# A change to a kernel

A Trainium2 kernel in Tile. Each change is traced through the code before it is run; then its result is given, and at the end why.

## The inputs

From the reference program:

~~~python
D_MODEL = 2048
BATCH = 1
SEQ = 512
DEPTH = 1
N_META = 16
BLOCK_Q = 128
SB_HEADS = 8
SB_HEAD_DIM = 128
SB_WIDTH = SB_HEADS * SB_HEAD_DIM
DIFF_HEADS = 8
DIFF_QK_DIM = 64
DIFF_V_DIM = 2 * DIFF_QK_DIM
DIFF_QK_WIDTH = DIFF_HEADS * 2 * DIFF_QK_DIM
DIFF_WIDTH = DIFF_HEADS * DIFF_V_DIM
MIX_WIDTH = SB_WIDTH + DIFF_WIDTH
IN_SIZES = (SB_WIDTH, SB_WIDTH, SB_WIDTH, SB_WIDTH,
            DIFF_QK_WIDTH, DIFF_QK_WIDTH, DIFF_WIDTH, DIFF_WIDTH)
IN_WIDTH = 4 * SB_WIDTH + 2 * DIFF_QK_WIDTH + 2 * DIFF_WIDTH
ROPE_THETA = 500000.0
ROT_DIM = DIFF_QK_DIM // 4
RMS_EPS = 1e-6
SUBLN_EPS = 1e-5
kernel_name = "hybrid_stickbreak_diffattn_layer"
_drawn_inputs = setup_inputs
def setup_inputs(seed: int = 0) -> dict:
    key = jax.random.key(seed)
    ks = jax.random.split(key, 13)
    f32 = jnp.float32
    x = jax.random.normal(ks[0], (BATCH, SEQ, D_MODEL), f32)
    meta = jax.random.normal(ks[1], (N_META, D_MODEL), f32)
    norm_w = 1.0 + 0.02 * jax.random.normal(ks[2], (DEPTH, D_MODEL), f32)
    w_in = jax.random.normal(ks[3], (DEPTH, D_MODEL, IN_WIDTH), f32) * D_MODEL ** -0.5
    q_norm_w = 1.0 + 0.02 * jax.random.normal(ks[4], (DEPTH, DIFF_QK_DIM), f32)
    k_norm_w = 1.0 + 0.02 * jax.random.normal(ks[5], (DEPTH, DIFF_QK_DIM), f32)
    lambda_q1 = 0.1 * jax.random.normal(ks[6], (DEPTH, DIFF_QK_DIM), f32)
    lambda_k1 = 0.1 * jax.random.normal(ks[7], (DEPTH, DIFF_QK_DIM), f32)
    lambda_q2 = 0.1 * jax.random.normal(ks[8], (DEPTH, DIFF_QK_DIM), f32)
    lambda_k2 = 0.1 * jax.random.normal(ks[9], (DEPTH, DIFF_QK_DIM), f32)
    subln_w = 1.0 + 0.02 * jax.random.normal(ks[10], (DEPTH, DIFF_V_DIM), f32)
    w_out = jax.random.normal(ks[11], (DEPTH, MIX_WIDTH, D_MODEL), f32) * MIX_WIDTH ** -0.5
    return {"x": x, "meta": meta, "norm_w": norm_w, "w_in": w_in,
            "q_norm_w": q_norm_w, "k_norm_w": k_norm_w,
            "lambda_q1": lambda_q1, "lambda_k1": lambda_k1,
            "lambda_q2": lambda_q2, "lambda_k2": lambda_k2,
            "subln_w": subln_w, "w_out": w_out}
def setup_inputs(seed=0):
    import zlib
    import numpy as np
    out = dict(_drawn_inputs(seed))
    spreads = {}
    factors = {'norm_w': 3.761,
     'q_norm_w': 8.0,
     'k_norm_w': 8.0,
     'lambda_q1': 6.971,
     'lambda_k2': 8.0,
     'subln_w': 22.897}
    for name, (base, spread) in spreads.items():
        noise = np.random.default_rng([zlib.crc32(name.encode()), seed]).standard_normal(out[name].shape)
        drawn = base * np.exp(spread * noise) if base else spread * noise
        out[name] = __import__('jax').numpy.asarray(drawn.astype(out[name].dtype))
    for name, factor in factors.items():
        out[name] = (out[name] * factor).astype(out[name].dtype)
    return out
~~~

## The kernel

This version passes the check below. Parts that the changes do not touch are left out, as marked.

~~~python
import math
from contextlib import ExitStack
import numpy as np
import concourse.bacc as bacc
import concourse.bass as bass
import concourse.tile as tile
from concourse import mybir
from concourse.bass_utils import run_bass_kernel_spmd
F32 = mybir.dt.float32
F32R = mybir.dt.float32r
BF16 = mybir.dt.bfloat16
AF = mybir.ActivationFunctionType
ALU = mybir.AluOpType
AX = mybir.AxisListType
P = 128
META = 16
SEQ = 512
T = META + SEQ
QH = SEQ // 2
MH = META // 2
TH = QH + MH
KT = 16
NH = 8
NB = SEQ // P
NKB = 5
UK = 4
F = 8
NS = F // (2 * UK)
NSTD = (KT - F) // UK
EPS = 1e-6
SUB_EPS = 1e-5
NEG = -1.0e30
SB_SCALE = 1.0 / math.sqrt(128.0)
DF_SCALE = 1.0 / 8.0
LAM_INIT = 0.8 - 0.6 * math.exp(-0.3 * 0)
C_ID, C_MSB, C_MDF, C_BLK, C_ONE = 0, 128, 256, 384, 512
C_COS = 640
C_SIN = C_COS + T
C_COL = C_SIN + T
C_N = C_COL + 8
M_NW, M_QW, M_KW, M_SW, M_LAM = 0, 16, 17, 18, 19
M_N = 19 + 256
SHUF = [(j + 8) if j < 8 else (j - 8) if j < 16 else j for j in range(32)]
B11, B21, B22, T1, T2, T3, T4 = range(7)
def pairs():
    o = []
    for h in range(NH):
        o += [("d_kv", h, 40 + h, 48 + h), ("d_qg", h, 32 + h, 56 + h)]
        o += [("s_kv", h, 8 + h, 16 + h), ("s_qg", h, h, 24 + h)]
    return o
def mix_order():
    return [e for h in range(NH) for e in (8 + h, h)]
def units():
    u = [(0, F + UK * n) for n in range(NSTD)]
    for e in range(2):
        for half in range(2):
            u += [(e, half * (F // 2) + UK * j) for j in range(NS)]
    u += [(1, F + UK * n) for n in range(NSTD)]
    return u
NU = len(units())
GRP = 2
def build(nc, tc, ctx, hT, win, wout, xres, prm, cst, out):
    V, S, G, PE = nc.vector, nc.scalar, nc.gpsimd, nc.tensor
    hp = tc.high_priority
    cp = ctx.enter_context(tc.tile_pool(name="cp", bufs=1))
    up = ctx.enter_context(tc.tile_pool(name="up", bufs=1))
    wp = ctx.enter_context(tc.tile_pool(name="wp", bufs=1))
    ap_ = ctx.enter_context(tc.tile_pool(name="ap", bufs=1))
    ww = ctx.enter_context(tc.tile_pool(name="ww", bufs=1))
    sp = ctx.enter_context(tc.tile_pool(name="sp", bufs=1))
    pp = ctx.enter_context(tc.tile_pool(name="pp", bufs=2, space=bass.MemoryType.PSUM))
    dp = ctx.enter_context(tc.tile_pool(name="dp", bufs=1, space=bass.MemoryType.DRAM))
    def ps_at(name):
        return pp.tile([P, 1024], F32, tag="at", name=name)
    def ps_pj(name):
        return pp.tile([P, 512], F32, tag="pj", name=name, bufs=4)
    def st_tile(name):
        return ww.tile([P, T], F32, tag="st", name=name, bufs=5)
    def w1_tile(name, dt=F32):
        return ww.tile([P, T], dt, tag="w1", name=name, bufs=2)
    def w2_tile(name, dt=F32):
        return ww.tile([P, T], dt, tag="w2", name=name, bufs=1)
    def w3_tile(name, dt=F32):
        return ww.tile([P, T], dt, tag="w3", name=name, bufs=1)
    half = lambda t: t.rearrange("p (c n) -> p c n", c=2)
    def place(t, c, q):
        return [(t[:, META + c * QH:META + (c + 1) * QH], slice(0, QH))] + (
            [] if q else [(t[:, c * MH:(c + 1) * MH], slice(QH, TH))])
    half_ps = lambda t: t.rearrange("p (c n) -> p c n", c=2)[:, :, :TH]
    def split(hi, lo, src):
        S.activation(hi, src, AF.Copy)
        V.tensor_tensor(lo, src, hi.bitcast(F32), op=ALU.subtract)
    nc.scalar.preload_act_table_set("natural_log_exp_and_others")
    pr = cp.tile([P, M_LAM], F32, name="pr")
    nc.scalar.dma_start(pr, prm[:, :M_LAM])
    plan = pairs()
    raw = {}
    wops = {}
    def w_load(s, g):
        t = wp.tile([P, GRP, UK, P], F32, tag="wr", name=f"wr{s}_{g}", bufs=4)
        nc.sync.dma_start(t, win[s, g])
        for j in range(GRP):
            raw[s, GRP * g + j] = t[:, j]
    def w_split(src, nm):
        hi = wp.tile([P, UK, P], F32R, tag="wh", name=nm + "_h", bufs=5)
        lo = wp.tile([P, UK, P], F32R, tag="wl", name=nm + "_l", bufs=5)
        split(hi, lo, src)
        return hi, lo
    def w_raw(s, which):
        if which == "e1":
            return [raw[s, n] for n in range(NSTD)]
        if which == "e2":
            return [raw[s, NU - NSTD + n] for n in range(NSTD)]
        q = ("a11", "a12", "a21", "a22").index(which)
        return [raw[s, NSTD + q * NS + j] for j in range(NS)]
    def w_prep(s, which):
        if s >= len(plan):
            return
        E = V if s == 0 else G
        nm = f"w{s}{which}"
        with hp(offset=600):
            if which == "s1":
                src = [wp.tile([P, UK, P], F32, tag="ws", name=f"ws{s}_{j}", bufs=NS) for j in range(NS)]
                for t, x, y in zip(src, w_raw(s, "a21"), w_raw(s, "a22")):
                    E.tensor_tensor(t, x, y, op=ALU.add)
                raw[s, "s"] = src
            elif which == "s2":
                src = raw[s, "s"]
                for t, x in zip(src, w_raw(s, "a11")):
                    E.tensor_tensor(t, t, x, op=ALU.subtract)
            elif which == "s4":
                src = w_raw(s, "a12")
                for t, x in zip(src, raw[s, "s"]):
                    E.tensor_tensor(t, t, x, op=ALU.subtract)
            elif which == "s3":
                src = w_raw(s, "a21")
                for t, x in zip(src, w_raw(s, "a11")):
                    E.tensor_tensor(t, x, t, op=ALU.subtract)
            else:
                src = w_raw(s, which)
            wops[s, which] = [w_split(x, f"{nm}{j}") for j, x in enumerate(src)]
    us = {}
    ut = []
    hts = {}
    ht_tags = [(ww, "st")] * 5 + [(ww, "w1")] * 2 + [(ap_, "ath"), (ap_, "atl")] * 2 + [
        (sp, "vh"), (sp, "vl"), (ww, "w2"), (ww, "w3"), (ww, "bc")]
    ht_bufs = {"st": 5, "w1": 2, "ath": 2, "atl": 2}
    def h_load(k):
        pool, tag = ht_tags.pop(0)
        hts[k] = pool.tile([P, T], F32, tag=tag, name=f"ht{k}", bufs=ht_bufs.get(tag, 1))
        nc.sync.dma_start(hts[k], hT[k])
        return hts[k]
    nw = lambda k: pr[:, M_NW + k:M_NW + k + 1]
    t = wp.tile([P, GRP, UK, P], F32, tag="wr", name="wr0_0", bufs=4)
    for j in range(GRP):
# ... lines 156 to 159 left out
    for k in range(F, KT):
# ... lines 161 to 163 left out
        hi = up.tile([P, T], F32R, tag=f"uh{k}", name=f"uh{k}")
        lo = up.tile([P, T], F32R, tag=f"ul{k}", name=f"ul{k}")
        S.activation(hi, ht, AF.Copy, scale=nw(k))
        V.scalar_tensor_tensor(lo, ht, nw(k), hi.bitcast(F32), op0=ALU.mult, op1=ALU.subtract)
        us[k] = (hi, lo)
    w_prep(0, "e2")
    for k in range(F // 2):
        if k == 2:
            w_load(0, 1)
        h1, h2 = h_load(k), h_load(k + F // 2)
        pool, tag = ((ap_, "a"), (sp, "dk"), (sp, "sk"))[k % 3]
        x = pool.tile([P, 8, TH], F32, tag=tag, name=f"x{k}")
        S.activation(x[:, 1::-1], half(h1), AF.Copy, scale=nw(k))
        V.tensor_scalar(x[:, 2:4], half(h2), nw(k + F // 2), None, op0=ALU.mult)
        V.tensor_tensor(x[:, 4], x[:, 0], x[:, 1], op=ALU.subtract)
        V.tensor_tensor(x[:, 6], x[:, 3], x[:, 0], op=ALU.subtract)
        V.tensor_tensor(x[:, 5], x[:, 3], x[:, 4], op=ALU.subtract)
        V.tensor_tensor(x[:, 7], x[:, 2], x[:, 5], op=ALU.subtract)
        hi = up.tile([P, 7, TH], F32R, tag=f"uth{k}", name=f"uth{k}")
        lo = up.tile([P, 7, TH], F32R, tag=f"utl{k}", name=f"utl{k}")
        S.activation(hi, x[:, 1:8], AF.Copy)
        (G if k == 2 else V).tensor_tensor(lo, x[:, 1:8], hi.bitcast(F32), op=ALU.subtract)
        ut.append((hi, lo))
    for g in range(2, NU // GRP - 1):
        w_load(0, g)
    ident = cp.tile([P, P], F32, name="ident")
    nc.sync.dma_start(ident, cst[:, C_ID:C_ID + P])
    cos_t = cp.tile([P, T], F32, name="cos_t")
    sin_t = cp.tile([P, T], F32, name="sin_t")
    cols = cp.tile([P, 8], F32, name="cols")
# ... lines 194 to 199 left out
    idb = cp.tile([P, P], BF16, name="idb")
    V.tensor_copy(idb, ident)
    msb = cp.tile([P, P], BF16, name="msb")
    V.tensor_copy(msb, stage[:, C_MSB - P:C_MSB])
    mdf = cp.tile([P, P], BF16, name="mdf")
    V.tensor_copy(mdf, stage[:, C_MDF - P:C_MDF])
    ones_in = cp.tile([P, P], F32R, name="ones_in")
    V.tensor_scalar(ones_in, stage[:, C_ONE - P:C_ONE], 1.0 / 16.0, None, op0=ALU.mult)
    ones_t = cp.tile([P, 1], F32, name="ones_t")
    V.memset(ones_t, 1.0)
    mhalf = cp.tile([P, 2 * NKB], F32, name="mhalf")
    V.memset(mhalf, -0.5)
    accs = []
    order = list(range(F, KT)) + [k + j for k in range(F // 2) for j in (0, F // 2)]
    for j, k in enumerate(order):
        E = V if j == 15 else G
        if j < 2:
            t = (ww, sp)[j].tile([P, T], F32, tag=("sh", "dq0")[j], name=f"acc{j}")
# ... lines 218 to 223 left out
    V.tensor_tensor(acc, acc, accs[1], op=ALU.add)
# ... lines 225 to 227 left out
    V.tensor_tensor(accl, acc, acch.bitcast(F32), op=ALU.subtract)
    rstd = cp.tile([P, T], F32, name="rstd")
# ... lines 230 to 232 left out
        cs = slice(c * TH, (c + 1) * TH)
# ... lines 234 to 238 left out
        for dst, sl in place(ms, c, False):
            V.tensor_scalar(dst, msv[:, c, sl], EPS, None, op0=ALU.add)
    S.activation(t, ms, AF.Ln)
    S.activation(rstd, t, AF.Exp, scale=-0.5)
    G.tensor_tensor(t, rstd, rstd, op=ALU.mult)
    V.tensor_tensor(t, ms, t, op=ALU.mult)
    V.tensor_scalar(t, t, -0.5, 1.5, op0=ALU.mult, op1=ALU.add)
    V.tensor_tensor(rstd, rstd, t, op=ALU.mult)
    rq = cp.tile([P, 4], F32, name="rq")
    rqs = cp.tile([P, 4], F32, name="rqs")
    nrqs = cp.tile([P, 4], F32, name="nrqs")
    rq2 = cp.tile([P, 4], F32, name="rq2")
    rk = cp.tile([P, NKB], F32, name="rk")
    rk2 = cp.tile([P, NKB], F32, name="rk2")
# ... lines 253 to 262 left out
    V.tensor_scalar(rqs, rq, SB_SCALE, None, op0=ALU.mult)
    V.tensor_scalar(nrqs, rq, -SB_SCALE, None, op0=ALU.mult)
    V.tensor_tensor(rq2, rq, rq, op=ALU.mult)
    V.tensor_tensor(rk2, rk, rk, op=ALU.mult)
    nlam = cp.tile([P, 1], F32, name="nlam")
# ... lines 268 to 271 left out
    ld = cp.tile([P, 2], F32, name="ld")
    le = cp.tile([P, 2], F32, name="le")
    V.tensor_tensor(lt, lv[:, :, 0, :], lv[:, :, 1, :], op=ALU.mult)
    V.tensor_reduce(ld, lt, axis=AX.X, op=ALU.add)
# ... lines 276 to 278 left out
    qw8 = cp.tile([P, 1], F32, name="qw8")
    V.tensor_scalar(qw8, pr[:, M_QW:M_QW + 1], DF_SCALE, None, op0=ALU.mult)
    kw = pr[:, M_KW:M_KW + 1]
    sw8 = cp.tile([P, 1], F32, name="sw8")
    V.tensor_scalar(sw8, pr[:, M_SW:M_SW + 1], 1.0 - LAM_INIT, None, op0=ALU.mult)
    def mm(o, w, u, start, stop, more=False):
        PE.matmul(o, w[0], u[0], start=start, stop=False, skip_group_check=more)
        PE.matmul(o, w[0], u[1], start=False, stop=False, skip_group_check=more)
        PE.matmul(o, w[1], u[0], start=False, stop=stop, skip_group_check=more)
    def product(o, ws, b, start, stop, more=False):
        n, m = NS * UK, o.shape[1]
        for k in range(n):
            w = [x[:, k % UK] for x in ws[k // UK]]
            u = [x[:, b, :m] for x in ut[k]]
            mm(o, w, u, start and k == 0, stop and k == n - 1, more)
    def plain(o, c, ws, start, stop, more=False, part=None):
        n, m = NSTD * UK, o.shape[1]
        for k in range(n) if part is None else range(part * UK, part * UK + UK):
            w = [x[:, k % UK] for x in ws[k // UK]]
            u = [x[:, c * TH:c * TH + m] for x in us[F + k]]
            mm(o, w, u, start and k == 0, stop and k == n - 1, more)
    def ev(name):
        return wp.tile([P, TH], F32, tag="ev", name=name, bufs=3)
    def proj_pair(s, res):
        o1, o2 = st_tile(f"o{s}a"), st_tile(f"o{s}b")
        res += [o1, o2]
        qonly = plan[s][0][2:] == "qg"
        n = QH if qonly else TH
        W = lambda which: wops[s, which]
        bank = lambda x: ps_pj(f"pj{s}{x}")[:, :n]
        def copied(n, o):
            t = ev(f"ev{s}_{n}")[:, :o.shape[1]]
            with hp(offset=600):
                S.activation(t, o, AF.Copy)
            return t
        def summed(o, c, x, y):
            with hp(offset=600):
                for dst, sl in place(o, c, qonly):
                    V.tensor_tensor(dst, x[:, sl], y[:, sl], op=ALU.add)
        if s == 0:
            b, e = bank("b"), bank("e")
            plain(b, 0, W("e1"), True, False)
            plain(e, 1, W("e1"), True, False)
            c, g = bank("c"), ps_at("pj0g")[:, :TH]
            plain(c, 0, W("e2"), True, False)
            plain(g, 1, W("e2"), True, True)
            g22 = w3_tile("g22")[:, :TH]
            S.activation(g22, g, AF.Copy)
            w_prep(s, "a11")
            w_prep(s, "s1")
            w_prep(s, "a12")
            w_prep(s, "s2")
        if s + 1 < len(plan):
            for g in range(NU // GRP):
                w_load(s + 1, g)
        a = bank("a")
        product(a, W("a11"), B11, True, True)
        m1 = copied(1, a)
        yield
        d = ps_at("pj0d")[:, :TH] if s == 0 else bank("d")
        w_prep(s, "s4")
        product(d, W("s1"), T1, True, True)
        m5 = copied(5, d)
        yield
        if s:
            b = bank("b")
            plain(b, 0, W("e1"), True, False)
            yield
            yield
        product(b, W("a12"), B21, False, True)
        summed(o1, 0, b, m1)
        w_prep(s, "s3")
        yield
        product(a, W("s2"), T2, False, True, True)
        u2 = copied(2, a)
        with hp(offset=600):
            G.tensor_tensor(m1, u2, m5, op=ALU.add)
        yield
        if s:
            e = bank("e")
            plain(e, 1, W("e1"), True, False)
            yield
            yield
        w_prep(s, "a22")
        product(e, W("s4"), B22, False, True)
        summed(o1, 1, e, m1)
        yield
        if s:
            w_prep(s, "e2")
        product(a, W("s3"), T3, False, True, True)
        u3 = copied(3, a)
        yield
        if s:
            c = bank("c")
        product(c, W("a22"), T4, s > 0, s == 0)
        w_prep(s + 1, "a11")
        yield
        if s:
            for j in range(NSTD):
                plain(c, 0, W("e2"), False, True, part=j)
                if j == NSTD - 1:
                    summed(o2, 0, c, u3)
                    w_prep(s + 1, "s1")
                yield
                plain(a, 1, W("e2"), False, True, True, part=j)
                if j < NSTD - 1:
                    yield
        else:
            summed(o2, 0, c, u3)
            w_prep(s + 1, "s1")
            with hp(offset=600):
                V.tensor_tensor(m5, m5, g22, op=ALU.add)
        w_prep(s + 1, "e1")
        summed(o2, 1, a, m5)
        yield
        w_prep(s + 1, "a12")
        w_prep(s + 1, "s2")
        yield
    at_off = [0, 256, 640, 1152]
    a_all = ap_.tile([P, 1792], F32, tag="a", name="a_all")
    G.memset(a_all, 0.0)
    a_t = [a_all[:, at_off[i]:at_off[i] + P * (i + 2)] for i in range(NB)]
    at4 = []
    for nm in ("h", "l"):
        t = ap_.tile([P, 256], F32R, tag="at4" + nm, name="at4" + nm)
        G.memset(t[:, 0:P].bitcast(F32), 0.0)
        at4.append(t)
    def v_tiles(raw_v, nm):
        G.tensor_tensor(raw_v, raw_v, rstd, op=ALU.mult)
        pt = ps_at(nm + "_pt")
        for b in range(NKB):
            m = min(P, T - b * P)
            PE.transpose(pt[:m, b * P:(b + 1) * P], raw_v[:, b * P:b * P + m], ident)
        vh = sp.tile([P, NKB, P], F32R, tag="vh", name=nm + "_vh")
        vl = sp.tile([P, NKB, P], F32R, tag="vl", name=nm + "_vl")
        pv = pt[:, :NKB * P].rearrange("p (b n) -> p b n", b=NKB)
        split(vh[:, :4], vl[:, :4], pv[:, :4])
        split(vh[:META, 4], vl[:META, 4], pv[:META, 4])
        return vh, vl
    def gate(g, nm):
        gf = g[:, META:]
        G.tensor_tensor(gf, gf, rstd[:, META:], op=ALU.mult)
        sg = w1_tile(nm + "_sg")[:, :SEQ]
        S.activation(sg, gf, AF.Sigmoid)
        G.tensor_tensor(gf, gf, sg, op=ALU.mult)
        return gf
    def s_views(ps, i):
        n = META + P * (i + 1)
        if n <= 512:
            return n, ps[:, :n], [(ps[:, :max(n, 256)], slice(0, max(n, 256)))], ps[:, n - P:n]
        v = half_ps(ps)
        return n, v, [(v[:, c], slice(c * TH, (c + 1) * TH)) for c in range(2)], v[:, 1, TH - P:]
    def sview(t, i):
        return t if i < 3 else half(t)
    def pv_product(vh, vl, nm, res):
        starts = [0, 112, 240, 256, 256]
        ops = []
        def turned(b):
            i0 = max(b - 1, 0)
            pt = ps_at(f"{nm}_at{b}")[:, :SEQ]
            kk = P if b < 4 else META
            for i in range(i0, NB):
                PE.transpose(pt[:kk, i * P:(i + 1) * P], a_t[i][:, b * P:b * P + kk], ident)
            if b < 4:
                h = ap_.tile([P, SEQ], F32R, tag="ath", name=f"{nm}_ah{b}", bufs=2)
                l = ap_.tile([P, SEQ], F32R, tag="atl", name=f"{nm}_al{b}", bufs=2)
                qs = slice(i0 * P, SEQ)
                split(h[:, qs], l[:, qs], pt[:, qs])
                h, l = h[:, starts[b]:], l[:, starts[b]:]
            else:
                h, l = at4
                split(h[:kk, P:], l[:kk, P:], pt[:kk, 3 * P:])
            ops.append((b, kk, h, l))
        turned(0)
        yield 1.3
        turned(1)
        yield 1.3
        po = ps_pj(nm + "_o")
        for n in range(NKB):
            b, kk, h, l = ops[n]
            qs = slice(starts[b], SEQ)
            for n_, (x, y) in enumerate(((vh, h), (vh, l), (vl, h))):
                PE.matmul(po[:, qs], x[:kk, b], y[:kk], start=(b == 0 and n_ == 0),
                          stop=(b == NKB - 1 and n_ == 2))
            if n + 2 < NKB:
                turned(n + 2)
            yield 1.3
        res.append(po)
    mixed_d = [dp.tile([P, SEQ], F32, tag=f"mix{e}", name=f"mixd{e}") for e in range(16)]
    def sb_keys(hd, rk_, kst):
        nm = f"sb{hd}"
        yield 0.5
        G.tensor_tensor(rk_, rk_, rstd, op=ALU.mult)
        sk = sp.tile([P, 4, T], F32R, tag="sk", name=nm + "_sk")
        split(sk[:, 0], sk[:, 1], rk_)
        kst.append(sk)
    def sb_head(hd, kst, rv, rq_, rg):
        nm = f"sb{hd}"
# ... lines 477 to 480 left out
        for i in range(NB):
# ... lines 482 to 498 left out
            yield 1.5 if i < 3 else 2.5
        vh, vl = v_tiles(rv, nm)
        yield 1
        gs = gate(rg, nm)
        res = []
        yield from pv_product(vh, vl, nm, res)
        po = res[0]
        V.tensor_tensor(gs, po, gs, op=ALU.mult)
        nc.sync.dma_start(mixed_d[hd], gs)
        yield 1
    lo_half, hi_half = slice(0, 64), slice(64, 128)
    halves = (lo_half, hi_half)
    def rope(x, ts, nm):
        n = ts.stop - ts.start
        sh = ww.tile([P, T], F32, tag="sh", name=nm + "_sh")[:, :n]
        V.stream_shuffle(sh, x, SHUF)
        G.tensor_tensor(sh, sh, sin_t[:, ts], op=ALU.mult)
        G.tensor_tensor(x, x, cos_t[:, ts], op=ALU.mult)
        V.tensor_tensor(x, x, sh, op=ALU.add)
    def small(nb, nm):
        return sp.tile([P, nb, 2], F32, tag="sm", name=nm, bufs=4)
    def rows_rsqrt(ms, nb, scale, scale2, eps, nm):
        bc = [P, nb, 2]
        m, r = small(nb, nm + "_m"), small(nb, nm + "_r")
        if scale2 is None:
            V.tensor_scalar(m, ms, eps, None, op0=ALU.add)
        else:
            V.tensor_tensor(m, ms, scale2.unsqueeze(2).to_broadcast(bc), op=ALU.mult)
            V.tensor_scalar(m, m, eps, None, op0=ALU.add)
        G.tensor_tensor(r, m, mhalf[:, :2 * nb].rearrange("p (a c) -> p a c", c=2), op=ALU.pow)
        if scale is not None:
            V.tensor_tensor(r, r, scale.unsqueeze(2).to_broadcast(bc), op=ALU.mult)
        return r
    def diff_q(hd, q, qst):
        nm = f"df{hd}"
# ... lines 534 to 536 left out
        S.activation(qf, qf, AF.Copy, scale=qw8)
# ... lines 538 to 543 left out
        for c in range(2):
            t = sp.tile([P, SEQ], F32R, tag=f"dq{c}", name=f"{nm}_qs{c}")
# ... lines 546 to 550 left out
    def diff_k(hd, k, kst):
        nm = f"df{hd}"
        ksq = w1_tile(nm + "_ksq")
        S.activation(ksq, k, AF.Square)
        S.activation(k, k, AF.Copy, scale=kw)
# ... lines 556 to 565 left out
        rd = dp.tile([2, T], F32, tag="rd", name=nm + "_rd", bufs=2)
# ... lines 567 to 569 left out
        bc = ww.tile([P, T], F32, tag="bc", name=nm + "_bc")
# ... lines 571 to 573 left out
        V.tensor_tensor(k, k, bc, op=ALU.mult)
        dk = sp.tile([P, 4, T], F32R, tag="dk", name=nm + "_dk")
# ... lines 576 to 584 left out
    def diff_head(hd, kst, rv, rq_, rg):
        nm = f"df{hd}"
# ... lines 587 to 589 left out
        for i in range(NB):
            qs = slice(i * P, (i + 1) * P)
            pts = []
            sums = sp.tile([P, 2], F32, tag="sums", name=f"{nm}_sum{i}", bufs=2)
            for c in range(2):
# ... lines 595 to 600 left out
                mxn = sp.tile([P, 1], F32, tag="mxn", name=f"{nm}_mx{i}{c}", bufs=4)
# ... lines 602 to 607 left out
            rec = sp.tile([P, 2], F32, tag="rec", name=f"{nm}_rec{i}", bufs=2)
            V.reciprocal(rec, sums)
            cf = sp.tile([P, 1], F32, tag="cf", name=f"{nm}_cf{i}", bufs=2)
# ... lines 611 to 614 left out
        vh, vl = v_tiles(rv, nm)
        yield 1
        gs = gate(rg, nm)
        res = []
        yield from pv_product(vh, vl, nm, res)
        po = res[0]
        osq = w1_tile(nm + "_osq")[:, :SEQ]
        S.activation(osq, po, AF.Square)
        V.tensor_tensor(gs, po, gs, op=ALU.mult)
# ... lines 624 to 628 left out
        rd = dp.tile([1, SEQ], F32, tag="ro", name=nm + "_ro", bufs=2)
        nc.sync.dma_start(rd.rearrange("o (b p) -> p (o b)", p=P), r[:, :, 0])
        bc = ww.tile([P, T], F32, tag="bc", name=nm + "_bo")[:, :SEQ]
        nc.sync.dma_start(bc, rd.to_broadcast([P, SEQ]))
        V.scalar_tensor_tensor(gs, gs, sw8, bc, op0=ALU.mult, op1=ALU.mult)
        nc.sync.dma_start(mixed_d[8 + hd], gs)
        yield 1
    class Pace:
        def __init__(self):
            self.gen, self.left = None, 0.0
        def start(self, gen):
            self.drain()
            self.gen, self.left = gen, 0.0
        def tick(self):
            self.left -= 1
            while self.gen is not None and self.left <= 0:
                x = next(self.gen, None)
                if x is None:
                    self.gen = None
                else:
                    self.left += x
        def drain(self):
            while self.gen is not None:
                self.left = 0
                self.tick()
    pace, early = Pace(), Pace()
    for s in range(0, len(plan), 2):
        kind, hd = plan[s][0], plan[s][1]
        res, kst = [], []
        for _ in proj_pair(s, res):
            pace.tick()
        early.start((diff_k if kind == "d_kv" else sb_keys)(hd, res[0], kst))
        for _ in proj_pair(s + 1, res):
            early.tick()
            pace.tick()
        early.drain()
        pace.start((diff_head if kind == "d_kv" else sb_head)(hd, kst, *res[1:]))
    pace.drain()
    spare = []
    for k in range(F // 2):
        for x in "hl":
            t = up.tile([P, 3, SEQ], F32R, tag=f"ut{x}{k}", name=f"mut{x}{k}")
            spare += [t[:, j] for j in range(3)]
    for k in range(F, KT):
        for x in "hl":
            if len(spare) < 32:
                spare.append(up.tile([P, SEQ], F32R, tag=f"u{x}{k}", name=f"mu{x}{k}"))
    mh, ml = spare[0:32:2], spare[1:32:2]
    for n, e in enumerate(mix_order()):
        mr = st_tile(f"mr{n}")[:, :SEQ]
        nc.sync.dma_start(mr, mixed_d[e])
        split(mh[n], ml[n], mr)
    for dc in range(4):
        if dc % 2 == 0:
            pss = [ps_pj(f"po{dc}_{j}") for j in range(4)]
        else:
            pss = [ps_at(f"po{dc}_{j}") for j in range(2)]
            pss = [pss[j // 2][:, (j % 2) * 512:(j % 2) * 512 + 512] for j in range(4)]
        for g in range(8):
            wr = wp.tile([P, 2, 512], F32, tag="wr", name=f"wor{dc}_{g}", bufs=4)
            nc.sync.dma_start(wr, wout[dc, g])
            for e2 in range(2):
                e = 2 * g + e2
                wh, wl = w_split(wr[:, e2].rearrange("p (a b) -> p a b", a=UK), f"wo{dc}_{e}")
                wh, wl = (t.rearrange("p a b -> p (a b)") for t in (wh, wl))
                for tb in range(NB):
                    ts = slice(tb * P, (tb + 1) * P)
                    for n, (lhs, rhs) in enumerate(((mh, wh), (mh, wl), (ml, wh))):
                        PE.matmul(pss[tb], lhs[e][:, ts], rhs, start=(e == 0 and n == 0),
                                  stop=(e == 15 and n == 2))
        for tb in range(NB):
            xr = w1_tile(f"xr{dc}_{tb}")[:, :512]
            nc.sync.dma_start(xr, xres[tb * P:(tb + 1) * P, dc * 512:(dc + 1) * 512])
            V.tensor_tensor(xr, pss[tb], xr, op=ALU.add)
            nc.sync.dma_start(out[tb * P:(tb + 1) * P, dc * 512:(dc + 1) * 512], xr)
def constants():
    c = np.zeros((P, C_N), np.float32)
    r = np.arange(P)
    c[:, C_ID:C_ID + P] = np.eye(P)
    c[:, C_MSB:C_MSB + P] = np.where(r[None, :] >= r[:, None], NEG, 0.0)
    c[:, C_MDF:C_MDF + P] = np.where(r[None, :] > r[:, None], NEG, 0.0)
    c[:, C_BLK:C_BLK + P] = np.where(r[None, :] // 64 == r[:, None] // 64, 1.0 / 64.0, 0.0)
    c[:, C_ONE:C_ONE + P] = 1.0 / 128.0
    inv = (np.float32(500000.0) ** (-np.arange(0, 16, 2, dtype=np.float32) / np.float32(16))).astype(np.float32)
    ang = np.arange(T, dtype=np.float32)[None, :] * inv[:, None]
    cos, sin = np.cos(ang).astype(np.float32), np.sin(ang).astype(np.float32)
    c[:, C_COS:C_COS + T] = 1.0
    for b in (0, 64):
        c[b:b + 8, C_COS:C_COS + T] = cos
        c[b + 8:b + 16, C_COS:C_COS + T] = cos
        c[b:b + 8, C_SIN:C_SIN + T] = -sin
        c[b + 8:b + 16, C_SIN:C_SIN + T] = sin
    c[:64, C_COL] = 1.0 / 64.0
    c[64:, C_COL + 1] = 1.0 / 64.0
    c[0, C_COL + 2] = 1.0
    c[:, C_COL + 4:C_COL + 6] = 1.0 / 128.0
    return c
def kernel(x, meta, norm_w, w_in, q_norm_w, k_norm_w, lambda_q1, lambda_k1,
           lambda_q2, lambda_k2, subln_w, w_out):
    f = lambda a: np.asarray(a)
    x, meta, w_in, w_out = f(x), f(meta), f(w_in), f(w_out)
    rows = [x[0, :QH], meta[:MH], x[0, QH:], meta[MH:]]
    hT = np.ascontiguousarray(np.concatenate(rows, 0).T.reshape(KT, P, T))
    w4 = w_in[0].reshape(KT, P, 64, P)
    ks = np.array([[k0 + j for j in range(UK)] for _, k0 in units()])
    es = np.array([[(e1, e2)[e] for e, _ in units()] for _, _, e1, e2 in pairs()])
    wi = np.empty((len(pairs()), NU // GRP, P, GRP, UK, P), np.float32)
    for s in range(len(pairs())):
        for n in range(NU):
            wi[s, n // GRP, :, n % GRP] = w4[ks[n], :, es[s, n], :].transpose(1, 0, 2)
    wo = np.ascontiguousarray(w_out[0].reshape(16, P, 2048)[mix_order()].reshape(8, 2, P, 4, 512).transpose(3, 0, 2, 1, 4))
    lam = np.concatenate([f(a).reshape(64) for a in (lambda_q1, lambda_k1, lambda_q2, lambda_k2)])
    prm = np.concatenate([
        f(norm_w)[0].reshape(KT, P).T,
        np.tile(f(q_norm_w)[0], 2)[:, None],
        np.tile(f(k_norm_w)[0], 2)[:, None],
        f(subln_w)[0][:, None],
        np.broadcast_to(lam[None, :], (P, 256))], axis=1)
    prm = np.ascontiguousarray(prm)
    arrays = {"in_hT": hT, "in_win": wi, "in_wout": wo, "in_x": np.ascontiguousarray(x[0]),
              "in_prm": prm, "in_cst": constants()}
    nc = bacc.Bacc("TRN2", target_bir_lowering=False, num_devices=1)
    args = [nc.dram_tensor(n, a.shape, mybir.dt.from_np(a.dtype), kind="ExternalInput").ap()
            for n, a in arrays.items()]
    out = nc.dram_tensor("out_0_dram", (SEQ, 2048), F32, kind="ExternalOutput").ap()
    with tile.TileContext(nc, schedule_with_timeline_sim=True) as tc, ExitStack() as ctx:
        build(nc, tc, ctx, *args, out)
    r = run_bass_kernel_spmd(nc, [arrays], core_ids=[0])
    return r.results[0]["out_0_dram"].reshape(1, SEQ, 2048)
~~~

## The check

Each version is built for the chip and then run in the instruction-level simulator with its race detector on. The run must end, and the outputs must be finite and agree with the reference within bounds. A version can fail by a data race, a semaphore race, a deadlock, NaN or inf, wrong values, a read of memory that it has not written, or a refusal by the build. The simulator fills memory that was never written with NaN and refuses most reads of bytes that still belong to an earlier tile. Tile gives a tile its slot at its first write; tiles of one tag take their slots in the order in which the code first writes them, while other ready work may be reordered; a deadlock over slots is found when the kernel is built.

## Change 1, to the kernel above

~~~diff
--- before.py
+++ after.py
@@ -48,6 +48,8 @@
         o += [("d_kv", h, 40 + h, 48 + h), ("d_qg", h, 32 + h, 56 + h)]
         o += [("s_kv", h, 8 + h, 16 + h), ("s_qg", h, h, 24 + h)]
     return o
+def out_pairs():
+    return [("o", 2 * i, 2 * i, 2 * i + 1) for i in range(8)]
 def mix_order():
     return [e for h in range(NH) for e in (8 + h, h)]
 def units():
@@ -59,7 +61,7 @@
     return u
 NU = len(units())
 GRP = 2
-def build(nc, tc, ctx, hT, win, wout, xres, prm, cst, out):
+def build(nc, tc, ctx, hT, win, wlast, xT, prm, cst, out):
     V, S, G, PE = nc.vector, nc.scalar, nc.gpsimd, nc.tensor
     hp = tc.high_priority
     cp = ctx.enter_context(tc.tile_pool(name="cp", bufs=1))
@@ -93,7 +95,9 @@
     nc.scalar.preload_act_table_set("natural_log_exp_and_others")
     pr = cp.tile([P, M_LAM], F32, name="pr")
     nc.scalar.dma_start(pr, prm[:, :M_LAM])
-    plan = pairs()
+    plan = pairs() + out_pairs()
+    last_in = len(pairs()) - 1
+    early_plain = (0, last_in, last_in + 1)
     raw = {}
     wops = {}
     def w_load(s, g):
@@ -101,6 +105,16 @@
         nc.sync.dma_start(t, win[s, g])
         for j in range(GRP):
             raw[s, GRP * g + j] = t[:, j]
+    def w_loads(s):
+        if s < len(plan):
+            gs = list(range(NU // GRP))
+            for g in [gs[0], gs[-1]] + gs[1:-1] if s in early_plain else gs:
+                w_load(s, g)
+    def prep_next(s, n):
+        normal, early = ("a11", "s1", "e1", ("a12", "s2")), ("e1", "e2", "a11", "s1")
+        steps = (early if s + 1 in early_plain else normal)[n]
+        for x in (steps,) if isinstance(steps, str) else steps:
+            w_prep(s + 1, x)
     def w_split(src, nm):
         hi = wp.tile([P, UK, P], F32R, tag="wh", name=nm + "_h", bufs=5)
         lo = wp.tile([P, UK, P], F32R, tag="wl", name=nm + "_l", bufs=5)
@@ -145,6 +159,9 @@
     ht_tags = [(ww, "st")] * 5 + [(ww, "w1")] * 2 + [(ap_, "ath"), (ap_, "atl")] * 2 + [
         (sp, "vh"), (sp, "vl"), (ww, "w2"), (ww, "w3"), (ww, "bc")]
     ht_bufs = {"st": 5, "w1": 2, "ath": 2, "atl": 2}
+    def combos(x):
+        for o, p, q in ((4, 0, 1), (6, 3, 0), (5, 3, 4), (7, 2, 5)):
+            V.tensor_tensor(x[:, o], x[:, p], x[:, q], op=ALU.subtract)
     def h_load(k):
         pool, tag = ht_tags.pop(0)
         hts[k] = pool.tile([P, T], F32, tag=tag, name=f"ht{k}", bufs=ht_bufs.get(tag, 1))
@@ -175,10 +192,7 @@
         x = pool.tile([P, 8, TH], F32, tag=tag, name=f"x{k}")
         S.activation(x[:, 1::-1], half(h1), AF.Copy, scale=nw(k))
         V.tensor_scalar(x[:, 2:4], half(h2), nw(k + F // 2), None, op0=ALU.mult)
-        V.tensor_tensor(x[:, 4], x[:, 0], x[:, 1], op=ALU.subtract)
-        V.tensor_tensor(x[:, 6], x[:, 3], x[:, 0], op=ALU.subtract)
-        V.tensor_tensor(x[:, 5], x[:, 3], x[:, 4], op=ALU.subtract)
-        V.tensor_tensor(x[:, 7], x[:, 2], x[:, 5], op=ALU.subtract)
+        combos(x)
         hi = up.tile([P, 7, TH], F32R, tag=f"uth{k}", name=f"uth{k}")
         lo = up.tile([P, 7, TH], F32R, tag=f"utl{k}", name=f"utl{k}")
         S.activation(hi, x[:, 1:8], AF.Copy)
@@ -281,6 +295,7 @@
     kw = pr[:, M_KW:M_KW + 1]
     sw8 = cp.tile([P, 1], F32, name="sw8")
     V.tensor_scalar(sw8, pr[:, M_SW:M_SW + 1], 1.0 - LAM_INIT, None, op0=ALU.mult)
+    ops = {"s": us, "t": ut}
     def mm(o, w, u, start, stop, more=False):
         PE.matmul(o, w[0], u[0], start=start, stop=False, skip_group_check=more)
         PE.matmul(o, w[0], u[1], start=False, stop=False, skip_group_check=more)
@@ -289,13 +304,13 @@
         n, m = NS * UK, o.shape[1]
         for k in range(n):
             w = [x[:, k % UK] for x in ws[k // UK]]
-            u = [x[:, b, :m] for x in ut[k]]
+            u = [x[:, b, :m] for x in ops["t"][k]]
             mm(o, w, u, start and k == 0, stop and k == n - 1, more)
-    def plain(o, c, ws, start, stop, more=False, part=None):
-        n, m = NSTD * UK, o.shape[1]
+    def plain(o, c, ws, start, stop, more=False, part=None, n=NSTD * UK):
+        m = o.shape[1]
         for k in range(n) if part is None else range(part * UK, part * UK + UK):
             w = [x[:, k % UK] for x in ws[k // UK]]
-            u = [x[:, c * TH:c * TH + m] for x in us[F + k]]
+            u = [x[:, c * TH:c * TH + m] for x in ops["s"][F + k]]
             mm(o, w, u, start and k == 0, stop and k == n - 1, more)
     def ev(name):
         return wp.tile([P, TH], F32, tag="ev", name=name, bufs=3)
@@ -315,32 +330,31 @@
             with hp(offset=600):
                 for dst, sl in place(o, c, qonly):
                     V.tensor_tensor(dst, x[:, sl], y[:, sl], op=ALU.add)
-        if s == 0:
+        early = s in early_plain
+        if early:
             b, e = bank("b"), bank("e")
             plain(b, 0, W("e1"), True, False)
             plain(e, 1, W("e1"), True, False)
-            c, g = bank("c"), ps_at("pj0g")[:, :TH]
+            c, g = bank("c"), ps_at(f"pj{s}g")[:, :n]
             plain(c, 0, W("e2"), True, False)
             plain(g, 1, W("e2"), True, True)
-            g22 = w3_tile("g22")[:, :TH]
-            S.activation(g22, g, AF.Copy)
-            w_prep(s, "a11")
-            w_prep(s, "s1")
+            for dst, sl in place(o2, 1, qonly):
+                S.activation(dst, g[:, sl], AF.Copy)
+            for x in ("a11", "s1") if s == 0 else ():
+                w_prep(s, x)
             w_prep(s, "a12")
             w_prep(s, "s2")
-        if s + 1 < len(plan):
-            for g in range(NU // GRP):
-                w_load(s + 1, g)
+        w_loads(s + 1)
         a = bank("a")
         product(a, W("a11"), B11, True, True)
         m1 = copied(1, a)
         yield
-        d = ps_at("pj0d")[:, :TH] if s == 0 else bank("d")
+        d = ps_at(f"pj{s}d")[:, :n] if early else bank("d")
         w_prep(s, "s4")
         product(d, W("s1"), T1, True, True)
         m5 = copied(5, d)
         yield
-        if s:
+        if not early:
             b = bank("b")
             plain(b, 0, W("e1"), True, False)
             yield
@@ -354,7 +368,7 @@
         with hp(offset=600):
             G.tensor_tensor(m1, u2, m5, op=ALU.add)
         yield
-        if s:
+        if not early:
             e = bank("e")
             plain(e, 1, W("e1"), True, False)
             yield
@@ -363,37 +377,148 @@
         product(e, W("s4"), B22, False, True)
         summed(o1, 1, e, m1)
         yield
-        if s:
+        if not early:
             w_prep(s, "e2")
         product(a, W("s3"), T3, False, True, True)
         u3 = copied(3, a)
         yield
-        if s:
+        if not early:
             c = bank("c")
-        product(c, W("a22"), T4, s > 0, s == 0)
-        w_prep(s + 1, "a11")
+        product(c, W("a22"), T4, not early, early)
+        prep_next(s, 0)
         yield
-        if s:
+        if not early:
             for j in range(NSTD):
                 plain(c, 0, W("e2"), False, True, part=j)
                 if j == NSTD - 1:
                     summed(o2, 0, c, u3)
-                    w_prep(s + 1, "s1")
+                    prep_next(s, 1)
                 yield
                 plain(a, 1, W("e2"), False, True, True, part=j)
                 if j < NSTD - 1:
                     yield
         else:
             summed(o2, 0, c, u3)
-            w_prep(s + 1, "s1")
+            prep_next(s, 1)
+        prep_next(s, 2)
+        if early:
             with hp(offset=600):
-                V.tensor_tensor(m5, m5, g22, op=ALU.add)
-        w_prep(s + 1, "e1")
-        summed(o2, 1, a, m5)
+                V.tensor_tensor(m5, a, m5, op=ALU.add)
+            for dst, sl in place(o2, 1, qonly):
+                V.tensor_tensor(dst, dst, m5[:, sl], op=ALU.add)
+        else:
+            summed(o2, 1, a, m5)
         yield
-        w_prep(s + 1, "a12")
-        w_prep(s + 1, "s2")
+        prep_next(s, 3)
         yield
+    def out_pair(s):
+        first, last = s in early_plain, s == len(plan) - 1
+        W = lambda which: wops[s, which]
+        bank = lambda x: ps_pj(f"pj{s}{x}")[:, :QH]
+        rows = plan[s][2:]
+        xr = [st_tile(f"xr{s}_{j}")[:, :SEQ] for j in range(2)]
+        for t, r in zip(xr, rows):
+            nc.sync.dma_start(t, xT[r])
+        xr = [half(t) for t in xr]
+        def copied(n, o):
+            t = ev(f"ev{s}_{n}")[:, :QH]
+            with hp(offset=600):
+                S.activation(t, o, AF.Copy)
+            return t
+        def add(j, c, y, E=G):
+            with hp(offset=600):
+                E.tensor_tensor(xr[j][:, c], xr[j][:, c], y, op=ALU.add)
+        def summed(j, c, o):
+            add(j, c, o, V)
+            if last or c == 1:
+                cs = slice(c if last else 0, c + 1)
+                nc.sync.dma_start(half(out[rows[j] * P:(rows[j] + 1) * P])[:, cs], xr[j][:, cs])
+        w_loads(s + 1)
+        if first:
+            n = NSTD * UK - 1
+            b, e, c = bank("b"), bank("e"), bank("c")
+            plain(b, 0, W("e1"), True, False, n=n)
+            yield 2
+            plain(e, 1, W("e1"), True, False, n=n)
+            yield 2
+            plain(c, 0, W("e2"), True, False, n=n)
+            yield 2
+            w_prep(s, "a12")
+            g = ps_at(f"pj{s}g")[:, :QH]
+            plain(g, 1, W("e2"), True, True, n=n)
+            add(1, 1, g, V)
+            yield 2
+            w_prep(s, "s2")
+            d = ps_at(f"pj{s}d")[:, :QH]
+        else:
+            d = bank("d")
+        w_prep(s, "s4")
+        product(d, W("s1"), T1, True, True)
+        m5 = copied(5, d)
+        add(0, 1, m5)
+        add(1, 1, m5)
+        yield 1
+        a = bank("a")
+        product(a, W("a11"), B11, True, True)
+        add(0, 0, copied(1, a))
+        yield 1
+        if not first:
+            b = bank("b")
+            plain(b, 0, W("e1"), True, False)
+            yield 2
+        product(b, W("a12"), B21, False, not first)
+        if not first:
+            summed(0, 0, b)
+        w_prep(s, "s3")
+        yield 1
+        product(a, W("s2"), T2, False, True, True)
+        add(0, 1, copied(2, a))
+        yield 1
+        if not first:
+            e = bank("e")
+            plain(e, 1, W("e1"), True, False)
+            yield 2
+        w_prep(s, "a22")
+        product(e, W("s4"), B22, False, not first)
+        if not first:
+            summed(0, 1, e)
+        yield 1
+        if not first:
+            w_prep(s, "e2")
+        product(a, W("s3"), T3, False, True, True)
+        add(1, 0, copied(3, a))
+        yield 1
+        if not first:
+            c = bank("c")
+        product(c, W("a22"), T4, not first, False)
+        prep_next(s, 0)
+        yield 1
+        if first:
+            prep_next(s, 1)
+            prep_next(s, 2)
+            while pace.gen is not None:
+                yield 1
+            for j, os in enumerate(((b, e), (c, a))):
+                w = [x[:, j] for x in wd]
+                for cc, o in enumerate(os):
+                    u = [x[:, cc * TH:cc * TH + QH] for x in ops["s"][KT - 1]]
+                    mm(o, w, u, False, True, o is a)
+                    summed(j, cc, o)
+        else:
+            for j in range(NSTD):
+                plain(c, 0, W("e2"), False, j == NSTD - 1, part=j)
+                if j == NSTD - 1:
+                    summed(1, 0, c)
+                    prep_next(s, 1)
+                yield 1
+                plain(a, 1, W("e2"), False, True, True, part=j)
+                if j < NSTD - 1:
+                    yield 1
+            prep_next(s, 2)
+            summed(1, 1, a)
+            yield 1
+        prep_next(s, 3)
+        yield 1
     at_off = [0, 256, 640, 1152]
     a_all = ap_.tile([P, 1792], F32, tag="a", name="a_all")
     G.memset(a_all, 0.0)
@@ -430,12 +555,17 @@
         return n, v, [(v[:, c], slice(c * TH, (c + 1) * TH)) for c in range(2)], v[:, 1, TH - P:]
     def sview(t, i):
         return t if i < 3 else half(t)
-    def pv_product(vh, vl, nm, res):
+    def pv_product(vh, vl, nm, res, last=False):
         starts = [0, 112, 240, 256, 256]
         ops = []
+        if last:
+            at = [ps_at(f"{nm}_at{j}") for j in range(2)]
         def turned(b):
             i0 = max(b - 1, 0)
-            pt = ps_at(f"{nm}_at{b}")[:, :SEQ]
+            if last:
+                pt = (at[0][:, :SEQ], at[1][:, :SEQ], at[1][:, SEQ:])[b % 3]
+            else:
+                pt = ps_at(f"{nm}_at{b}")[:, :SEQ]
             kk = P if b < 4 else META
             for i in range(i0, NB):
                 PE.transpose(pt[:kk, i * P:(i + 1) * P], a_t[i][:, b * P:b * P + kk], ident)
@@ -453,7 +583,7 @@
         yield 1.3
         turned(1)
         yield 1.3
-        po = ps_pj(nm + "_o")
+        po = at[0][:, SEQ:] if last else ps_pj(nm + "_o")
         for n in range(NKB):
             b, kk, h, l = ops[n]
             qs = slice(starts[b], SEQ)
@@ -501,10 +631,16 @@
         yield 1
         gs = gate(rg, nm)
         res = []
-        yield from pv_product(vh, vl, nm, res)
+        last = hd == NH - 1
+        yield from pv_product(vh, vl, nm, res, last)
         po = res[0]
-        V.tensor_tensor(gs, po, gs, op=ALU.mult)
-        nc.sync.dma_start(mixed_d[hd], gs)
+        if last:
+            V.tensor_tensor(gs, po, gs, op=ALU.mult)
+            hi, lo = ops["s"][KT - 1]
+            split(half(hi)[:, :, :QH], half(lo)[:, :, :QH], half(gs))
+        else:
+            V.tensor_tensor(gs, po, gs, op=ALU.mult)
+            nc.sync.dma_start(mixed_d[hd], gs)
         yield 1
     lo_half, hi_half = slice(0, 64), slice(64, 128)
     halves = (lo_half, hi_half)
@@ -663,44 +799,33 @@
             pace.tick()
         early.drain()
         pace.start((diff_head if kind == "d_kv" else sb_head)(hd, kst, *res[1:]))
-    pace.drain()
-    spare = []
+    order = mix_order()
+    ops["t"], ops["s"] = [], {}
+    for k in range(F, KT):
+        ops["s"][k] = tuple(up.tile([P, T], F32R, tag=f"u{x}{k}", name=f"mu{x}{k}") for x in "hl")
+    wds = ww.tile([P, T], F32, tag="sh", name="wds")[:, :2 * P].rearrange("p (a n) -> p a n", a=2)
+    nc.sync.dma_start(wds, wlast)
+    wd = [sp.tile([P, SEQ], F32R, tag=f"dq{j}", name=f"wd{j}")[:, :2 * P].rearrange("p (a n) -> p a n", a=2)
+          for j in range(2)]
+    split(*wd, wds)
+    mrs = [sp.tile([P, 4, SEQ], F32, tag="dk", name=f"mr{j}") for j in range(2)]
+    for k in range(F, KT - 1):
+        t = mrs[(k - F) // 4][:, k % 4]
+        nc.sync.dma_start(t, mixed_d[order[k]])
+        split(*(half(x)[:, :, :QH] for x in ops["s"][k]), half(t))
     for k in range(F // 2):
-        for x in "hl":
-            t = up.tile([P, 3, SEQ], F32R, tag=f"ut{x}{k}", name=f"mut{x}{k}")
-            spare += [t[:, j] for j in range(3)]
-    for k in range(F, KT):
-        for x in "hl":
-            if len(spare) < 32:
-                spare.append(up.tile([P, SEQ], F32R, tag=f"u{x}{k}", name=f"mu{x}{k}"))
-    mh, ml = spare[0:32:2], spare[1:32:2]
-    for n, e in enumerate(mix_order()):
-        mr = st_tile(f"mr{n}")[:, :SEQ]
-        nc.sync.dma_start(mr, mixed_d[e])
-        split(mh[n], ml[n], mr)
-    for dc in range(4):
-        if dc % 2 == 0:
-            pss = [ps_pj(f"po{dc}_{j}") for j in range(4)]
-        else:
-            pss = [ps_at(f"po{dc}_{j}") for j in range(2)]
-            pss = [pss[j // 2][:, (j % 2) * 512:(j % 2) * 512 + 512] for j in range(4)]
-        for g in range(8):
-            wr = wp.tile([P, 2, 512], F32, tag="wr", name=f"wor{dc}_{g}", bufs=4)
-            nc.sync.dma_start(wr, wout[dc, g])
-            for e2 in range(2):
-                e = 2 * g + e2
-                wh, wl = w_split(wr[:, e2].rearrange("p (a b) -> p a b", a=UK), f"wo{dc}_{e}")
-                wh, wl = (t.rearrange("p a b -> p (a b)") for t in (wh, wl))
-                for tb in range(NB):
-                    ts = slice(tb * P, (tb + 1) * P)
-                    for n, (lhs, rhs) in enumerate(((mh, wh), (mh, wl), (ml, wh))):
-                        PE.matmul(pss[tb], lhs[e][:, ts], rhs, start=(e == 0 and n == 0),
-                                  stop=(e == 15 and n == 2))
-        for tb in range(NB):
-            xr = w1_tile(f"xr{dc}_{tb}")[:, :512]
-            nc.sync.dma_start(xr, xres[tb * P:(tb + 1) * P, dc * 512:(dc + 1) * 512])
-            V.tensor_tensor(xr, pss[tb], xr, op=ALU.add)
-            nc.sync.dma_start(out[tb * P:(tb + 1) * P, dc * 512:(dc + 1) * 512], xr)
+        x = sp.tile([P, 8, QH], F32, tag="dk", name=f"mx{k}")
+        for j in range(2):
+            nc.sync.dma_start(x[:, 1 - j], half(mixed_d[order[k]])[:, j])
+        nc.sync.dma_start(x[:, 2:4], half(mixed_d[order[k + F // 2]]))
+        combos(x)
+        hl = [up.tile([P, 7, TH], F32R, tag=f"ut{y}{k}", name=f"mut{y}{k}")[:, :, :QH] for y in "hl"]
+        split(*hl, x[:, 1:8])
+        ops["t"].append(hl)
+    for s in range(last_in + 1, len(plan)):
+        for n in out_pair(s):
+            for _ in range(n):
+                pace.tick()
 def constants():
     c = np.zeros((P, C_N), np.float32)
     r = np.arange(P)
@@ -730,13 +855,14 @@
     rows = [x[0, :QH], meta[:MH], x[0, QH:], meta[MH:]]
     hT = np.ascontiguousarray(np.concatenate(rows, 0).T.reshape(KT, P, T))
     w4 = w_in[0].reshape(KT, P, 64, P)
-    ks = np.array([[k0 + j for j in range(UK)] for _, k0 in units()])
-    es = np.array([[(e1, e2)[e] for e, _ in units()] for _, _, e1, e2 in pairs()])
-    wi = np.empty((len(pairs()), NU // GRP, P, GRP, UK, P), np.float32)
-    for s in range(len(pairs())):
-        for n in range(NU):
-            wi[s, n // GRP, :, n % GRP] = w4[ks[n], :, es[s, n], :].transpose(1, 0, 2)
-    wo = np.ascontiguousarray(w_out[0].reshape(16, P, 2048)[mix_order()].reshape(8, 2, P, 4, 512).transpose(3, 0, 2, 1, 4))
+    o4 = w_out[0].reshape(KT, P, 16, P)[mix_order()]
+    plan = [(w4, e) for _, _, *e in pairs()] + [(o4, e) for _, _, *e in out_pairs()]
+    wi = np.empty((len(plan), NU // GRP, P, GRP, UK, P), np.float32)
+    for s, (w, es) in enumerate(plan):
+        for n, (e, k) in enumerate(units()):
+            wi[s, n // GRP, :, n % GRP] = w[k:k + UK, :, es[e], :].transpose(1, 0, 2)
+    wl = np.ascontiguousarray(o4[KT - 1, :, :2])
+    xT = np.ascontiguousarray(x[0].T.reshape(16, P, SEQ))
     lam = np.concatenate([f(a).reshape(64) for a in (lambda_q1, lambda_k1, lambda_q2, lambda_k2)])
     prm = np.concatenate([
         f(norm_w)[0].reshape(KT, P).T,
@@ -745,13 +871,13 @@
         f(subln_w)[0][:, None],
         np.broadcast_to(lam[None, :], (P, 256))], axis=1)
     prm = np.ascontiguousarray(prm)
-    arrays = {"in_hT": hT, "in_win": wi, "in_wout": wo, "in_x": np.ascontiguousarray(x[0]),
+    arrays = {"in_hT": hT, "in_win": wi, "in_wlast": wl, "in_xT": xT,
               "in_prm": prm, "in_cst": constants()}
     nc = bacc.Bacc("TRN2", target_bir_lowering=False, num_devices=1)
     args = [nc.dram_tensor(n, a.shape, mybir.dt.from_np(a.dtype), kind="ExternalInput").ap()
             for n, a in arrays.items()]
-    out = nc.dram_tensor("out_0_dram", (SEQ, 2048), F32, kind="ExternalOutput").ap()
+    out = nc.dram_tensor("out_0_dram", (2048, SEQ), F32, kind="ExternalOutput").ap()
     with tile.TileContext(nc, schedule_with_timeline_sim=True) as tc, ExitStack() as ctx:
         build(nc, tc, ctx, *args, out)
     r = run_bass_kernel_spmd(nc, [arrays], core_ids=[0])
-    return r.results[0]["out_0_dram"].reshape(1, SEQ, 2048)
+    return np.ascontiguousarray(r.results[0]["out_0_dram"].T).reshape(1, SEQ, 2048)
~~~

### Trace

1. The diff in order:
 - `out_pairs()` adds eight entries `("o", 2i, 2i, 2i+1)`.
 - `build` takes `wlast` and `xT` in place of `wout` and `xres`.
 - `plan = pairs() + out_pairs()`; `last_in` and `early_plain` are new.
 - `w_loads` and `prep_next` are new; they touch tags `wr`, `wh`, `wl`, `ws`.
 - `combos` folds four subtractions.
 - `ops` redirects the operands of `product` and `plain`; `plain` gains `n`.
 - `proj_pair` generalises the `s == 0` path to `early`, and `g22` moves into `o2`.
 - `out_pair` is new: tags `st`, `ev`, `pj`, `at`, and stores to `out`.
 - `pv_product` gains `last`, which packs the `at` tiles.
 - `sb_head` for `hd == 7` splits into `ops["s"][KT - 1]` instead of storing to DRAM.
 - The tail drops `pace.drain()` and the old output product. It creates new `up` tiles, `wd` and `mrs`, then loops `out_pair`.
 - The host packs `wi` for the whole plan and transposes the output.

2. Constants. NS = 8/8 = 1, NSTD = 2, and `units()` gives 2 + 4 + 2 = 8 entries, so NU = 8 in four groups: g0 = e1, g1 = a11 and a12, g2 = a21 and a22, g3 = e2. `pairs()` has 32 entries, so `last_in` = 31 and `early_plain` = (0, 31, 32). `len(plan)` is now 40.

3. Weight slots at s = 30. Normal preparation ends with a22 and e2 (two tiles); `prep_next(30, ·)` then makes e1 (2), e2 (2), a11 and s1. That is six tiles on `wh` with 5 slots. Can s1 get a slot? It can take the slot of e1[0], which is freed by `plain(b…)` and `plain(e…)` of s = 31. Those need only e1 and two `pj` banks, not s1, so they can run ahead. No cycle here.

4. Load order. For s = 31, `[gs[0], gs[-1]] + gs[1:-1]` gives g0, g3, g1, g2, matching the early order e1, e2, a11, s1. The four `wr` slots of s = 30 are freed by its e1, then s4/s3, a22 and e2 preparations. This also closes.

5. PSUM in the early path at s = 31: b, e, c and a fill the four `pj` slots, while g and d take `at`. The open groups b, e, c and a sit in separate banks. For `hd == 7`, `pv_product` uses `at` there, but the partner at that time is sb_head(7) only during s ≥ 32; during s = 31 the pacing generator is an earlier head, diff_head(7), whose `ps_pj(nm + "_o")` competes with four held `pj` banks. `po` can wait until a bank of s = 31 is released, and the products of s = 31 need nothing from it. The printed lines show no cycle in that.

6. Which loop drives the plan? The main loop reads `for s in range(0, len(plan), 2):`. The last hunk starts at old line 663 with context `pace.tick()`, `early.drain()`, `pace.start(...)`; the loop header stands above it in no hunk. The previous hunk leaves an offset of 136, and 663 + 136 = 799 as printed. The header is therefore unchanged. With `len(plan)` = 40, s runs 0, 2, …, 30, and then 32, 34, 36, 38.

7. Trip s = 32: `kind` is "o" and `hd` is 0. `proj_pair(32, res)` runs with `"o"[2:]` empty, so `qonly` is false. It finds `wops[32, "e1"]` and the rest from `prep_next(31, ·)`. Since `kind` is not "d_kv", `sb_keys(0, …)` and `sb_head(0, …)` start. Trips 34, 36 and 38 give `hd` = 4, 8 and 12. All eight output entries are thus run as input projections, and attention heads on meaningless operands would store again into `mixed_d[0]`, `[4]`, `[8]`, `[12]`. Parts of `proj_pair` callers such as `sb_head` are left out, but these calls and stores are printed.

8. Then the tail runs `for s in range(last_in + 1, len(plan)): out_pair(s)`, a second pass over 32..39. Who prepares `wops[32, …]` for it? `out_pair(32)` itself prepares only a12, s2, s4, s3 and a22. It uses `W("e1")`, `W("e2")`, `W("s1")` and `W("a11")` as left by `prep_next(31, ·)`. `prep_next(39, ·)` reaches `w_prep(40, …)`, which returns at once. So `out_pair(32)` reads the very tiles made before the first pass.

9. Can those tiles stay alive that long? The four e1 and e2 tiles, a11 and s1 are six tiles on five slots. Their accessors now include matmuls of `out_pair(32)`, after all of s = 32..39, and a slot is released only after all accessors. The first write of s1(32) needs the slot of an earlier tile; e1, e2 and a11 are all held for `out_pair(32)`. `proj_pair(32)` needs s1 for `product(d, W("s1"), …)`, and the later `pj` tiles, including those of `out_pair(32)`, are first written after its own. The second use of e1 therefore lies behind work that waits for s1. That closes a cycle.

10. A second test with `ws`, which has `bufs=NS` = 1. `ws32_0` is read and rewritten again by `w_prep(32, "s2")` in `out_pair(32)`. That split writes a `wh` tile later in tag order than the split of `ws33_0`. `ws33_0` cannot be first written until `ws32_0` is released, and that release needs the later split. The same kind of cycle, independent of PSUM.

11. Further damage. sb_head(7), started at s = 30, is drained no later than the `pace.start` of s = 32, while `ops["s"]` is still `us`. Its split goes into the old `us[15]`. The new tile pair for k = 15 is created afterwards, and `mrs` covers only `range(F, KT - 1)`, so nothing writes it. `out_pair(32)` reads `ops["s"][KT - 1]` in its last products: a read of an unwritten tile.

12. Remaining places. `wd` fits its `dq` tiles (256 of 512 columns). The `dk` tiles of 4·512 and 8·256 floats fit 4·528. The host `wi` shape follows `len(plan)`, and the transposed store matches `xT` row blocks. These close.

13. Ranking. Slot deadlock is found when the kernel is built and holds on every schedule, since two tags give a cycle. The overwritten mixes would come later in the simulator. How a builder treats a never-written tile or repeated tile names is not shown, so some chance remains of another refusal first. The forecast is a deadlock over slots.

Verdict before the run: it deadlocks (chance of passing: 3 in 100).

### Result

The version deadlocked.

~~~text
DeadlockException: Deadlock detected!
Tile mr1_14273 (needed by I-14286, InstDMACopy from kernel.py::814) is waiting for a slot of tag 'dk' of pool 'sp' (bufs=1); all of that tag's slots are held by mr0_14272.
Tile muh8_14250 (needed by I-14275, InstActivation from kernel.py::93) is waiting for a slot of tag 'uh8' of pool 'up' (bufs=1); all of that tag's slots are held by uh8_96.
Tile muh10_14254 (needed by I-14281, InstActivation from kernel.py::93) is waiting for a slot of tag 'uh10' of pool 'up' (bufs=1); all of that tag's slots are held by uh10_106.
Tile muh11_14256 (needed by I-14284, InstActivation from kernel.py::93) is waiting for a slot of tag 'uh11' of pool 'up' (bufs=1); all of that tag's slots are held by uh11_112.
Tile wr33_2_11780 (needed by I-11781, InstDMACopy from kernel.py::105) is waiting for a slot of tag 'wr' of pool 'wp' (bufs=4); all of that tag's slots are held by wr32_1_11440, wr32_2_11442, wr33_0_11776, wr33_1_11778.
Tile w32s10_h_11638 (needed by I-11640, InstActivation from kernel.py::93) is waiting for a slot of tag 'wh' of pool 'wp' (bufs=5); all of that tag's slots are held by w32a110_h_11627, w32e10_h_11603, w32e11_h_11607, w32e20_h_11619, w32e21_h_11623.
If the tiles on a line above must be live at the same time, raise bufs= for their tag or give some of them another tag.
  line 880, in kernel: with tile.TileContext(nc, schedule_with_timeline_sim=True) as tc, ExitStack() as ctx:
~~~

## Trying a fix

Steps 6 to 9 found it. The message's wh line has w32s10_h waiting for five slots held by e10, e11, e20, e21 and a110 of 32; wr33_2 shows trip 32 started. Its dk and up waits follow. The input loop must stop after last_in, leaving 32 to 39 to out_pair.

~~~diff
--- before.py
+++ after.py
@@ -789,5 +789,5 @@
                 self.tick()
     pace, early = Pace(), Pace()
-    for s in range(0, len(plan), 2):
+    for s in range(0, last_in + 1, 2):
         kind, hd = plan[s][0], plan[s][1]
         res, kst = [], []
~~~

Trips end at s = 30, so e1 of 32 is last read by out_pair(32)'s plain products and its slot serves s1. sb_head(7) then runs after ops is replaced and writes k = 15. Four pj banks stay open, but its last product uses at. The three live inputs and two xr tiles fill the five st slots exactly. Risk remains in left-out score lines and the first run of the output values. Chance of passing: 83 in 100.

The patched version passed the check.

The run confirms that the one changed bound cures the fault for the check; the patched version was not run on a chip. It takes back nothing of the change and adds no order among `out_pair` products: only the input loop's trips over entries 32 to 39 go. The pass of the whole check also bears out the values from `sb_head(7)`'s split, but no run tested any other hunk alone. The printed code shows no second place to mend.

## Why change 1 failed

The rule that decides the case is Tile's: a slot is released only after all accessors of its tile, and tiles of one tag are first written in code order. A second reader therefore closes a cycle where it cannot run until the code that needs the slot has run; here the `pj` tiles of `out_pair(32)` come after those of `proj_pair(32)`, which needs s1.

Before the change `plan` held only the 32 entries of `pairs()`, and `proj_pair` was the one reader of each entry's prepared weights, so `len(plan)` was a safe bound.

On a chip. The build stops while the instructions are being ordered, so no program exists and nothing reaches a chip.

The trace in hindsight. Steps 6 to 9 decided it: unchanged loop header, entries run twice, s1 as the sixth tile on five `wh` slots.

Step 6 is false in "The last hunk starts at old line 663": two hunks follow it, at 730 and 745. The offset 136 (130 + 6) is right. Step 7 is wrong to call `sb_head` a caller of `proj_pair`: the input loop calls `proj_pair` and starts `sb_head` beside it.

Step 10's `ws` cycle is not in the message and was not run separately. Step 11's second fault follows from the printed code: in the failing version `sb_head(7)` would drain while `ops["s"]` is `us`, so the new k = 15 tile would have no writer. The patched version lacks it, because the last input trip is s = 30, whose `pace.start` only stores `sb_head(7)`; it is first ticked in the `out_pair` loop, after `ops["s"]` is replaced. The result settles step 13's doubt about another refusal coming first.

To carry over. When a change appends entries to a list that an existing loop runs over by its length, look for that loop header outside the hunks. If the entries get a second pass, check which tiles the later reads keep holding against the `bufs` of their tags.
